# A change to a kernel

A Trainium2 kernel in raw Bass. Each change is traced through the code before it is run; then its result is given, and at the end why.

## The inputs

From the reference program:

~~~python
D_MODEL = 1024
BATCH = 1
SEQ = 256
DEPTH = 2
GRID_W = 64
CTX_LEN = 256
ROPE_BASE = 10000.0
LN_EPS = 1e-5
DEEPNORM_ALPHA = (2 * DEPTH) ** 0.25
DEEPNORM_BETA = (8 * DEPTH) ** -0.25
N_EVEN = (DEPTH + 1) // 2
N_ODD = DEPTH // 2
H_A = 4
DK_A = D_MODEL // 8
DV_A = D_MODEL // 8
CHUNK_A = 128
RET_EXP_FWD = 5.0
RET_EXP_BWD = 5.5
H_B = 4
DK_B = D_MODEL // 16
DV_B = D_MODEL // 8
GLA_RANK = 16
GLA_TAU = 16.0
CHUNK_B = 64
AB_SPLITS = (H_A * DK_A, H_A * DK_A, H_A * DV_A, H_A * DV_A,
             H_B * DK_B, H_B * DK_B, H_B * DV_B, H_B * DV_B, GLA_RANK, GLA_RANK)
AB_IN = sum(AB_SPLITS)
AB_OUT = H_A * DV_A + H_B * DV_B
H_C = 8
DH_C = D_MODEL // 16
DV_C = 2 * DH_C
Q_BLOCK = 128
C_SPLITS = (H_C * 2 * DH_C, H_C * 2 * DH_C, H_C * DV_C)
C_IN = sum(C_SPLITS)
C_OUT = H_C * DV_C
LAMBDA_STD = 0.1
N_GROUPS = 4
EXPERTS_PER_GROUP = 8
N_EXPERTS = N_GROUPS * EXPERTS_PER_GROUP
TOP_K_EXPERT = 2
D_EXPERT = D_MODEL // 2
MOE_BLOCK = 128
N_ODD_2 = DEPTH // 2
def setup_inputs(seed=0):
    out = dict(first_inputs(seed))
    for name, value in second_inputs(seed + 1).items():
        if name != "x":
            out[name + "_2"] = value
    return out
def setup_inputs(seed=0):
    import zlib
    import numpy as np
    out = dict(_drawn_inputs(seed))
    spreads = {}
    factors = {'ada_b': 7.418,
     'ln1_b': 3.44,
     'ln2_b': 3.356,
     'ab_w_lr_f': 7.678,
     'ab_b_lr_f': 24.279,
     'ab_w_lr_b': 6.684,
     'ab_b_lr_b': 8.0,
     'ab_gn_a': 8.0,
     'ab_gn_b': 8.0,
     'c_lq1': 7.359,
     'c_lk1': 6.981,
     'c_lq2': 8.0,
     'c_lk2': 6.637,
     'c_subln_g': 8.0,
     'moe_b_grp': 8.0,
     'moe_b_rexp': 8.0,
     'ctx_2': 4.907,
     'a_q_ln_g_2': 8.0,
     'a_kv_ln_g_2': 8.0,
     'a_w_uq_2': 2.962,
     'a_w_uk_2': 3.304,
     'a_q_norm_g_2': 8.0,
     'a_k_norm_g_2': 8.0,
     'b_conf_dw_b_2': 8.0,
     'b_conf_ln_g_2': 42.873,
     'b_conf_ln_b_2': 119.047,
     'norm2_g_2': 5.653}
    for name, (base, spread) in spreads.items():
        noise = np.random.default_rng([zlib.crc32(name.encode()), seed]).standard_normal(out[name].shape)
        drawn = base * np.exp(spread * noise) if base else spread * noise
        out[name] = jnp.asarray(drawn.astype(out[name].dtype))
    for name, factor in factors.items():
        out[name] = (out[name] * factor).astype(out[name].dtype)
    return out
~~~

## The kernel

This version passes the check below. Parts that the changes do not touch are left out, as marked.

~~~python
from contextlib import ExitStack
import math
import numpy as np
import concourse.bass as bass
# ... lines 5 to 10 stand in the diff
AX_X = mybir.AxisListType.X
P = 128
D = 1024
KT = D // P
SEQ = 256
T = 2 * SEQ
# ... lines 17 to 23 stand in the diff
NG, EPG = 4, 8
# ... lines 25 to 30 stand in the diff
    tok = np.arange(SEQ)
    inv = 10000.0 ** (-np.arange(quarter, dtype=np.float64) / quarter)
    row, col = (tok // 64)[:, None] * inv, (tok % 64)[:, None] * inv
# ... lines 34 to 76 left out
class Count:
    def __init__(self, sem):
        self.sem, self.base, self.total = sem, 0, 0
    def up(self, times=1):
        self.total += times
        return self.sem
    def at(self, k):
        return self.base + k
def dims(ap, *free):
    return bass.AP(tensor=ap.tensor, offset=ap.offset, ap=[list(ap.ap[0])] + [list(f) for f in free])
def rows_to_all(ap_row, n):
    return bass.AP(tensor=ap_row.tensor, offset=ap_row.offset, ap=[[0, P], [1, n]])
def build_program(nc, I, out, debug=None):
# ... lines 90 to 92 left out
class Program:
    def __init__(self, nc, ctx, I, out, debug):
        self.nc, self.I, self.out, self.debug = nc, I, out, debug
# ... lines 96 to 102 left out
        self.bank = [ctx.enter_context(nc.psum_tensor(f"bank{i}", [P, 512], F32)) for i in range(8)]
# ... lines 104 to 106 left out
        self.actT = sb("actT", KT * T)
# ... lines 108 to 110 left out
        self.stat = sb("stat", 512)
        self.pw = sb("pw", 64)
        self.arena = sb("arena", ARENA)
        self.ident = self.misc[:, 0:P]
        self.before = self.misc[:, P:2 * P]
        self.ones = self.misc[:, 2 * P:3 * P]
        self.iota = self.misc[:, 3 * P:4 * P]
# ... lines 118 to 122 left out
        self.act_done = count("act_done")
        self.dve_done = count("dve_done")
        self.pool_done = count("pool_done")
        self.params_in = count("params_in")
        self.dve_chain = count("dve_chain")
        self.act_chain = count("act_chain")
        self.pool_chain = count("pool_chain")
# ... lines 130 to 136 stand in the diff
        self.sent = 0
        self.used = 0
    def stage(self):
        for c in self.counts:
            c.base = c.total
        return self.nc.Block(no_gpsimd_drain=True)
    def linker(self, eng, chain):
        def link(ins):
            ins.then_inc(chain.up(), 1)
            eng.wait_ge(chain.sem, chain.total)
# ... lines 147 to 157 left out
        _, k, n = self.W[i]
        s = i % R
        return self.ring[:, s * SLOT:s * SLOT + k * n].rearrange("p (k n) -> p k n", k=k)
    def feed(self, sp, upto):
        while self.sent < min(upto, len(self.W)):
            i = self.sent
            if i >= R:
                sem, value = self.freed[i - R]
                sp.wait_ge(sem, value)
            sp.dma_start(self.slot(i), self.W[i][0]).then_inc(self.loaded[i % R], 16)
# ... lines 168 to 170 left out
    def frees(self, w, c):
        self.freed[w] = (c.sem, c.total)
# ... lines 173 to 175 left out
    def A(self, off, n):
        assert off + n <= ARENA, (off, n)
        return self.arena[:, off:off + n]
# ... lines 179 to 182 left out
        for ci, (ns, tiles, _) in enumerate(chunks):
# ... lines 184 to 217 left out
            def _(sp):
                self.feed(sp, self.used + R)
            if params:
                @block.gpsimd
                def _(pool):
                    self.load_params(pool, params)
# ... lines 224 to 242 left out
    def st_transpose(self, src, nt, put, prep=None, nb=KT, bw=P, scale=1.0):
        nc = self.nc
        G = -(-nb // 4)
# ... lines 246 to 262 left out
            def _(act):
                for n in range(0, len(groups), 2):
                    dst, bank = taken(act, n)
                    nc.scalar.activation(dst, bank, ACT.Copy, scale=scale)
# ... lines 267 to 314 left out
    def st_add_norm(self, y, nt, i_gate, g_row, b_row, buf, finish=None):
# ... lines 316 to 318 left out
            def _(pool):
                self.load_params(pool, [(buf[:, 0:D], rows_to_all(g_row, D)), (buf[:, D:2 * D], rows_to_all(b_row, D))])
                self.rstd(pool, nt, self.dve_done.at(1))
# ... lines 322 to 347 left out
            def _(dve):
                for half, v in enumerate(cvecs):
                    ins = nc.vector.tensor_copy(dims(self.scx[:, 64 * half:], [P, KT], [1, 64]),
                                                dims(self.cols[:, 8 * v:], [1, KT], [0, 64]))
                ins.then_inc(self.dve_done.up(), 1)
# ... lines 353 to 358 left out
        nc, I = self.nc, self.I
# ... lines 360 to 362 left out
            def _(sp):
                self.feed(sp, R)
# ... lines 365 to 376 left out
            def _(act):
                act.wait_ge(self.params_in.sem, self.params_in.at(64))
                nc.scalar.activation(self.stat[:, 0:32], self.cols[:, 0:32], ACT.Silu).then_inc(self.act_done.up(), 1)
                act.wait_ge(self.act_done.sem, self.act_done.at(1))
                nc.scalar.activation(self.cols[:, 0:32], self.stat[:, 0:32], ACT.Copy)
    def rope(self, link, view, n, step, width, quarter, cos, sin, tmp):
# ... lines 383 to 386 left out
        for k in range(2):
            part = lambda ap, s, off: dims(ap[:, off * quarter:], [s, n], [2 * quarter, m], [1, quarter])
# ... lines 389 to 392 left out
    def mixer_ab(self):
        nc, I = self.nc, self.I
        O, VA, G, QKB, VB, LRT, QBT, XX = 0, 4096, 6144, 10240, 12288, 14336, 14848, 16896
        A = self.A
# ... lines 397 to 400 left out
        def dest(c, t):
            off = [O + t * D, O + t * D + 512, VA + t * 512, G + t * D, QKB + t * 512, VB + t * 512,
# ... lines 403 to 409 left out
            def _(pool):
                self.load_params(pool, [(A(rope_at, 512).rearrange("p (t n) -> p t n", t=2),
                                         I["k_rope_a"].rearrange("(t p) n -> p t n", p=P))])
# ... lines 413 to 428 left out
            def _(sp):
                self.feed(sp, self.used + R)
# ... lines 431 to 447 left out
        with self.stage() as block:
            @block.gpsimd
            def _(pool):
                self.load_params(pool, [(A(TAB[2 * i], 2048), I["k_ret"][:, 2048 * i:2048 * (i + 1)]) for i in range(2)])
# ... lines 452 to 459 left out
            def att(h, n, j, t):
                off = 1536 * (h % 2) + 512 * n + SEQ * j + P * t
# ... lines 462 to 479 left out
                    mm.then_inc(self.sem["mix_done"].up(), 1)
            @block.vector
            def _(dve):
                dve.wait_ge(self.params_in.sem, self.params_in.at(32))
                for h in range(4):
                    dve.wait_ge(self.pe_done.sem, self.pe_done.at(h + 1))
                    if h >= 2:
                        dve.wait_ge(self.sem["mix_done"].sem, self.sem["mix_done"].at(h - 1))
                    for n in range(3):
                        off = 1536 * (h % 2) + 512 * n
# ... lines 490 to 493 left out
            def _(act):
                for h in range(4):
                    act.wait_ge(self.sem["mix_done"].sem, self.sem["mix_done"].at(h + 1))
                    nc.scalar.activation(dims(A(O + h * P, 1), [D, 4], [1, P]), self.bank[6 + h % 2][:, :],
                                         ACT.Copy).then_inc(self.act_done.up(), 1)
# ... lines 499 to 511 left out
            def _(pe):
                pe.wait_ge(self.params_in.sem, self.params_in.at(80))
                for t in range(4):
                    nc.tensor.matmul(self.bank[t][:, :], self.arena[0:32, LRT + t * P:LRT + (t + 1) * P],
                                     wlr(slice(0, 32), 0, 512), start=True, stop=True).then_inc(self.pe_done.up(), 1)
# ... lines 517 to 529 left out
            def _(act):
                act.wait_ge(self.dve_done.sem, self.dve_done.at(1))
                nc.scalar.activation(self.actT[:, 0:2048], self.actT[:, 0:2048], ACT.Exp, scale=-1.0).then_inc(self.act_done.up(), 1)
                act.wait_ge(self.act_done.sem, self.act_done.at(1))
                nc.scalar.activation(self.actT[:, 0:2048], self.actT[:, 0:2048], ACT.Ln, bias=1.0).then_inc(self.act_done.up(), 1)
# ... lines 535 to 541 left out
            def _(pool):
                self.load_params(pool, [(A(GN, 512), rows_to_all(I["ab_gn_a"][0], 512)), (A(GN + 512, 512), rows_to_all(I["ab_gn_b"][0], 512))])
                self.rstd(pool, 32, self.dve_done.at(1))
            @block.scalar
            def _(act):
                nc.scalar.activation(A(XX + 1024, 4096), A(G, 4096), ACT.Silu).then_inc(self.act_done.up(), 1)
# ... lines 548 to 572 left out
    def gla_pair(self, pair, at):
        nc, A = self.nc, self.A
        QT, KTb = at["QBT"] + pair * T, at["QBT"] + 2 * T + pair * T
        LA, GT, QD, KD, KTT, KTOK = at["LA"], at["GT"], at["QD"], at["KD"], at["KTT"], at["KTOK"]
        actT = self.actT
# ... lines 578 to 580 left out
        with self.stage() as block:
# ... lines 582 to 609 left out
            def _(dve):
                for n in range(6):
                    dve.wait_ge(self.act_done.sem, self.act_done.at(n + 1))
# ... lines 613 to 662 left out
        with self.stage() as block:
            @block.tensor
            def _(pe):
                for h in range(2):
                    for t in range(4):
                        bank, col = self.bank[2 * h + t // 2], t % 2 * P
# ... lines 669 to 687 left out
        I = self.I
# ... lines 689 to 692 left out
    def expert_sources(self, layer, e):
        I, H = self.I, DE // 2
        pick = lambda w: w[layer][bass.ds(e, 1), :, :]
        cols = lambda w, c: pick(w)[:, :, c * H:(c + 1) * H].rearrange("o (k p) n -> p (o k) n", p=P)
        rows = lambda w, c: pick(w)[:, c * H:(c + 1) * H, :].rearrange("o (k p) n -> p (o k) n", p=P)
        g, u, d = I["moe_w_gate"], I["moe_w_up"], I["moe_w_down"]
        return [(cols(g, 0), KT, H), (cols(g, 1), KT, H), (cols(u, 0), KT, H), (cols(u, 1), KT, H),
# ... lines 700 to 708 stand in the diff
        L, GL, GM, GI, GF, GE, ES, EM, EI, EF = [W0 + 160 * i for i in range(10)]
        TMP, C1, V = W0 + 1600, W0 + 1800, W0 + 1900
        self.OV = W0 + 2000
        X = AX_X
        with self.stage() as block:
            @block.gpsimd
            def _(pool):
                self.load_params(pool, [
# ... lines 717 to 728 stand in the diff
                for t in range(nt):
                    for k in range(KT):
                        mm = nc.tensor.matmul(self.bank[t][:, 0:36], tok(t, k), A(WR + 36 * k, 36), start=(k == 0), stop=(k == KT - 1))
# ... lines 732 to 739 left out
            def _(dve):
# ... lines 741 to 755 left out
                V_.tensor_tensor(dims(A(GE, 1), [4, nt], [1, NG]), dims(A(L, 1), [36, nt], [1, NG]),
                                 dims(A(GM, 1), [8, nt], [0, NG]), ALU.subtract).then_inc(self.dve_done.up(), 1)
# ... lines 758 to 771 left out
                V_.tensor_tensor(A(V, nt), dims(A(EM + 1, 1), [8, nt]), dims(A(EM, 1), [8, nt]), ALU.subtract).then_inc(self.dve_done.up(), 1)
# ... lines 773 to 778 left out
                for t in range(nt):
# ... lines 780 to 786 stand in the diff
                link(V_.reciprocal(A(C1, nt), A(C1, nt)))
# ... lines 788 to 800 left out
                for t in range(nt):
                    ins = V_.scalar_tensor_tensor(dims(A(RS + t, 1), [nt, NE]), self.bank[4][:, NE * t:NE * (t + 1)], 1.0,
                                                  A(M + NE * t, NE), ALU.add, ALU.mult)
# ... lines 804 to 813 stand in the diff
        PAIRS = NE // 2
        bank = self.bank
        def per_turn(name, n):
# ... lines 817 to 834 stand in the diff
            @block.tensor
            def _(pe):
                pe.wait_ge(self.dve_done.sem, self.dve_done.at(1))
                gather(0).then_inc(sm["gather_done"].up(), 1)
            @block.scalar
            def _(act):
                act.wait_ge(sm["gather_done"].sem, sm["gather_done"].at(1))
                nc.scalar.activation(xs(0), bank[2][:, :], ACT.Copy).then_inc(sm["xs_ready"].up(), 1)
        with self.stage() as block:
            gateup_done, b_gu = per_turn("gateup_done", 2)
# ... lines 845 to 850 stand in the diff
            ys_ready, b_ys = per_turn("ys_ready", 2)
            h_ready, b_h = per_turn("h_ready", 2)
            pick_ready, b_pk = per_turn("pick_ready", 2)
# ... lines 854 to 857 left out
            def slot_free(sp, j, e):
                if j == 3:
                    sp.wait_ge(gateup_done, e + b_gu + 1)
                elif j == 5:
                    sp.wait_ge(down_done, e + b_dn + 1)
                else:
                    sp.wait_ge(used4, e * 4 + (base_w + 1 + min(j, 3)))
# ... lines 865 to 881 left out
            def _(pe):
                def piece(j, i, p):
# ... lines 884 to 886 left out
                    _, k, n = self.expert_slots[j]
# ... lines 888 to 900 stand in the diff
                        for half in range(2):
                            for f in range(2):
                                mm = nc.tensor.matmul(bank[4 + half][64 * i:64 * i + 64, :], A(HT + 256 * i + S * (2 * j + f), S),
# ... lines 904 to 906 left out
                with pe.Fori(0, PAIRS) as p:
                    pe.wait_ge(xs_ready, p * 2 + b_xs)
# ... lines 909 to 911 left out
                    for n in range(2 * nt):
                        t, half = n // 2, n % 2
                        if n >= 2:
# ... lines 915 to 923 stand in the diff
                    pe.wait_ge(weigh_ready, p + (b_we + 1))
                    pe.wait_ge(added, p * (2 * nt) + (b_ad + 2 * nt))
# ... lines 926 to 943 stand in the diff
                    for half in range(2):
                        ins = nc.scalar.activation(self.arena[rows, YS + half * 512:YS + half * 512 + 512], bank[4 + half][rows, :], ACT.Copy)
# ... lines 946 to 963 stand in the diff
                    pick(2 * p + 1, 1).then_inc(pick_ready, 1)
# ... lines 965 to 974 left out
                    pick(2 * p + 2, 0).then_inc(pick_ready, 1)
                    h(1, p)
                    dve.wait_ge(turned, p + (b_tu + 1))
                    nc.vector.tensor_copy(A(Q, P * nt), bank[6][:, 0:P * nt]).then_inc(turn_out, 1)
        with self.stage() as block:
            @block.tensor
            def _(pe):
                for n in range(2 * nt):
                    nc.tensor.matmul(bank[n][:, :], A(Q + n // 2 * P, P), A(YS + n % 2 * 512, 512),
                                     start=True, stop=True).then_inc(self.pe_done.up(), 1)
            @block.vector
            def _(dve):
                for n in range(2 * nt):
                    dve.wait_ge(self.pe_done.sem, self.pe_done.at(n + 1))
                    y = A(Y + n * 512, 512)
                    nc.vector.tensor_tensor(y, y, bank[n][:, :], ALU.add)
        self.overflow(layer, nt)
        self.st_add_norm(y_t, nt, 5, I["ln2_g"][layer], I["ln2_b"][layer], A(YS, 2048))
    def overflow_tables(self, link, nt):
        nc, A, V_ = self.nc, self.A, self.nc.vector
        n_ob = self.n_overflow(nt)
        CNT, NB, CUM, EID, OFF, FIN = [self.OV + 32 * i for i in range(6)]
# ... lines 997 to 1013 left out
        self.OFF, self.FIN = OFF, FIN
    def n_overflow(self, nt):
# ... lines 1016 to 1025 stand in the diff
        def expert(eng, ob):
            return eng.value_load(A(FIN + 1, n_ob)[0:1, bass.ds(ob, 1)].bitcast(I32), min_val=0, max_val=NE - 1)
        with self.stage() as block:
            @block.sync
            def _(sp):
                there = blocks(sp)
                with sp.Fori(0, n_ob) as ob:
                    with sp.If(there > ob):
                        e = expert(sp, ob)
                        for j, (src, k, n) in enumerate(self.expert_sources(layer, e)):
# ... lines 1036 to 1060 stand in the diff
            @block.scalar
            def _(act):
# ... lines 1063 to 1075 stand in the diff
            @block.tensor
            def _(pe):
                there = blocks(pe)
# ... lines 1079 to 1104 stand in the diff
                            for half in range(2):
                                for f in range(2):
                                    mm = nc.tensor.matmul(bank[4 + half][0:64, :], A(HT + S * (2 * j + f), S), w[:, f, half * 512:(half + 1) * 512],
                                                          start=(j == 0 and f == 0), stop=(j == 1 and f == 1))
# ... lines 1109 to 1117 stand in the diff
            sm[k] for k in ("score_done", "max_done", "exp_done", "mix_done", "turned", "aT_ready", "o_done", "o_out"))
        prob = lambda i, c: A(P0 + (i % 2) * 1024 + c * 512, 512)
# ... lines 1120 to 1124 left out
        with self.stage() as block:
            @block.tensor
            def _(pe):
                def scores(i):
# ... lines 1129 to 1133 left out
                    mm.then_inc(score_done.up(), 1)
                def turn(i):
                    pe.wait_ge(mix_done.sem, mix_done.at(i + 1))
                    if i >= 2:
                        pe.wait_ge(aT_ready.sem, aT_ready.at(i - 1))
# ... lines 1139 to 1141 left out
                def values(i):
                    pe.wait_ge(aT_ready.sem, aT_ready.at(i + 1))
                    if i >= 2:
                        pe.wait_ge(o_out.sem, o_out.at(i - 1))
# ... lines 1146 to 1148 left out
                    mm.then_inc(o_done.up(), 1)
# ... lines 1150 to 1159 left out
            def _(dve):
                link = self.linker(dve, self.dve_chain)
                def maxima(i):
                    dve.wait_ge(score_done.sem, score_done.at(i + 1))
# ... lines 1164 to 1170 left out
                def mix(i):
                    dve.wait_ge(exp_done.sem, exp_done.at(i + 1))
                    if i >= 2:
                        dve.wait_ge(turned.sem, turned.at(i - 1))
                        dve.wait_ge(o_out.sem, o_out.at(i - 1))
                    rec = nc.vector.reciprocal(dims(small(i, REC), [1, ncomp]), dims(small(i, SUM), [1, ncomp]))
                    if ncomp == 1:
                        rec.then_inc(mix_done.up(), 1)
# ... lines 1179 to 1182 left out
                    nc.vector.scalar_tensor_tensor(mixed(i), prob(i, 0), small(i, REC), mixed(i), ALU.mult,
                                                   ALU.subtract).then_inc(mix_done.up(), 1)
# ... lines 1185 to 1190 left out
            def _(act):
                def exps(i):
                    act.wait_ge(max_done.sem, max_done.at(i + 1))
                    if i >= 2:
                        act.wait_ge(mix_done.sem, mix_done.at(i - 1))
# ... lines 1196 to 1200 left out
                def take_turned(i):
                    act.wait_ge(turned.sem, turned.at(i + 1))
                    if i >= 2:
                        act.wait_ge(o_done.sem, o_done.at(i - 1))
# ... lines 1205 to 1221 left out
            def _(pool):
                self.load_params(pool, [(buf[64 * (t % 2):64 * (t % 2) + 64, (t // 2) * D:(t // 2 + 1) * D],
                                         self.xres[0:64, t * D:(t + 1) * D]) for t in range(4)])
            @block.vector
            def _(dve):
                dve.wait_ge(self.params_in.sem, self.params_in.at(64))
                nc.vector.tensor_copy(self.xres[:, 0:2 * D], buf)
    def mixer_c(self):
        nc, I, A = self.nc, self.I, self.A
        QR, K, V, QT, KTT, O, XX = 0, 2048, 6144, 10240, 12288, 16384, 18432
# ... lines 1232 to 1242 left out
            def _(pool):
                self.load_params(pool, [(A(XX, 256).rearrange("p (t n) -> p t n", t=2), I["k_rope_c"].rearrange("(t p) n -> p t n", p=P))] +
                                 [(A(LQ + 512 * i, 512), rows_to_all(I[n][0].rearrange("h d -> (h d)"), 512))
                                  for i, n in enumerate(("c_lq1", "c_lk1", "c_lq2", "c_lk2"))])
# ... lines 1247 to 1263 left out
            def _(act):
                act.wait_ge(self.dve_done.sem, self.dve_done.at(1))
                nc.scalar.activation(A(LAM, 16), A(LAM, 16), ACT.Exp).then_inc(self.act_done.up(), 1)
# ... lines 1267 to 1277 left out
            def _(pool):
                self.load_params(pool, [(A(GN, D), rows_to_all(I["c_subln_g"][0], D))])
                self.rstd(pool, 16, self.dve_done.at(1))
# ... lines 1281 to 1295 left out
        nc, A = self.nc, self.A
        with self.stage() as block:
            @block.gpsimd
            def _(pool):
                self.load_params(pool, [(A(G, D), rows_to_all(g_row, D))])
                self.rstd(pool, nt, self.dve_done.at(1))
# ... lines 1302 to 1327 left out
        nc, A = self.nc, self.A
# ... lines 1329 to 1331 left out
            def _(pool):
                self.load_params(pool, [(A(G, width), rows_to_all(g_row, width))])
                self.rstd(pool, n, self.dve_done.at(1))
# ... lines 1335 to 1342 left out
    def mixer_mla(self):
        nc, I, A = self.nc, self.I, self.A
        CQ, KV, UF, CQT, CKT, QM, KM, VM = 0, 768, 1920, 2944, 3712, 4736, 6272, 9344
        QT, KTT, FT, O, XX = 11392, 13440, 17536, 19584, 20608
        Z = 0
        with self.stage() as block:
            @block.gpsimd
            def _(pool):
                self.load_params(pool, [(self.arena[0:64, Z + t * D:Z + (t + 1) * D],
                                         self.xres[64 * (t % 2):64 * (t % 2) + 64, (t // 2) * D:(t // 2 + 1) * D]) for t in range(4)] +
                    [(self.arena[64:128, Z:Z + 4 * D].rearrange("p (t d) -> p t d", t=4), I["ctx_2"][0].rearrange("(t p) d -> p t d", p=64))])
                pool.wait_ge(self.params_in.sem, self.params_in.at(80))
# ... lines 1355 to 1369 left out
            def _(dve):
                for t in range(4):
                    nc.vector.tensor_copy(dims(A(KM + 768 * t, 1), [96, 8], [1, 64]), dims(A(XX + 512 * t, 1), [64, 8], [1, 64]))
                    nc.vector.tensor_copy(dims(A(KM + 768 * t + 64, 1), [96, 8], [1, 32]), dims(A(KV + 288 * t + 256, 1), [0, 8], [1, 32]))
# ... lines 1374 to 1378 left out
            def _(pool):
                self.load_params(pool, [(A(XX, 128).rearrange("p (t n) -> p t n", t=2), I["k_rope_m"].rearrange("(t p) n -> p t n", p=P)),
                                        (A(DT, 1024), I["k_dft_tok"]), (A(DC, 256), I["k_dft_ch"])])
# ... lines 1382 to 1421 left out
    def plan_ffn(self, l):
        I, H = self.I, 256
# ... lines 1424 to 1430 left out
    def ffn(self, l):
        nc, I, A, bank, sm = self.nc, self.I, self.A, self.bank, self.sem
        Z, SG, H, TMP = 0, 2048, 3072, 4096
# ... lines 1434 to 1437 left out
        gateup_done, silu_done, h_ready, down_done = (sm[k] for k in ("gateup_done", "silu_done", "h_ready", "down_done"))
        with self.stage() as block:
# ... lines 1440 to 1474 left out
            def _(sp):
                self.feed(sp, self.used + R)
            @block.scalar
            def _(act):
                for j in range(n):
                    act.wait_ge(gateup_done.sem, gateup_done.at(j + 1))
                    if j >= 2:
                        act.wait_ge(h_ready.sem, h_ready.at(j - 1))
                    nc.scalar.activation(A(SG + 512 * (j % 2), 512), bank[2 * (j % 2)][:, :], ACT.Silu).then_inc(silu_done.up(), 1)
            @block.vector
            def _(dve):
                link = self.linker(dve, self.dve_chain)
                for j in range(n):
                    dve.wait_ge(silu_done.sem, silu_done.at(j + 1))
                    if j >= 2:
                        dve.wait_ge(down_done.sem, down_done.at(j - 1))
                    nc.vector.tensor_tensor(A(H + 512 * (j % 2), 512), A(SG + 512 * (j % 2), 512), bank[2 * (j % 2) + 1][:, :],
                                            ALU.mult).then_inc(h_ready.up(), 1)
# ... lines 1493 to 1497 left out
    def mixer_conv(self):
        nc, I, A, bank, actT = self.nc, self.I, self.A, self.bank, self.actT
        U, CB, SB_, CV, XC, SQ, RW, PC = 2048, 7168, 8400, 9600, 10624, 11648, 12672, 13200
# ... lines 1501 to 1505 left out
        with self.stage() as block:
# ... lines 1507 to 1527 left out
            def _(sp):
                self.feed(sp, self.used + R)
# ... lines 1530 to 1538 left out
            def _(act):
                for j in range(0, 10, 2):
                    act.wait_ge(self.pe_done.sem, self.pe_done.at(j + 1))
                    nc.scalar.activation(A(U + 512 * j, 512), bank[j % 6][:, :], ACT.Sigmoid if j == 2 else ACT.Copy).then_inc(self.act_done.up(), 1)
# ... lines 1543 to 1552 left out
        with self.stage() as block:
            @block.vector
            def _(dve):
# ... lines 1556 to 1563 left out
                for tap in range(31):
                    for c in range(4):
                        acc, x = A(CV + SEQ * c, SEQ), A(CB + CW * c + tap, SEQ)
# ... lines 1567 to 1574 stand in the diff
                        acc, x = A(SQ + SEQ * c, SEQ), A(SB_ + SW * c + tap, SEQ)
# ... lines 1576 to 1585 left out
                dve.wait_ge(self.pe_done.sem, self.pe_done.at(2))
# ... lines 1587 to 1593 stand in the diff
                for n, src in enumerate((CV, SQ)):
                    pe.wait_ge(self.dve_done.sem, self.dve_done.at(n + 1))
# ... lines 1596 to 1607 stand in the diff
        self.st_linear(lambda m, k: actT[:, k * T + m * P:k * T + m * P + P], [(2, [0, 1], 512)] * 2,
# ... lines 1609 to 1611 left out
        I = self.I
# ... lines 1613 to 1663 left out
    def store(self, nt):
        nc = self.nc
        with self.stage() as block:
            @block.sync
            def _(sp):
                rows = self.out[0] if not self.debug else self.out
                sp.dma_start(rows.rearrange("(t p) d -> p t d", p=P), self.xres[:, 0:nt * D].rearrange("p (t d) -> p t d", t=nt)).then_inc(self.sem["stored"].up(16), 16)
                sp.wait_ge(self.sem["stored"].sem, self.sem["stored"].at(16))
# ... lines 1672 to 1676 left out
    I = {n: nc.dram_tensor(n, a.shape, mybir.dt.from_np(a.dtype), kind="ExternalInput").ap() for n, a in arrays.items()}
# ... lines 1678 to 1681 left out
~~~

## The check

Each version is built for the chip and then run in the instruction-level simulator with its race detector on. The run must end, and the outputs must be finite and agree with the reference within bounds. A version can fail by a data race, a semaphore race, a deadlock, NaN or inf, wrong values, a read of memory that it has not written, or a refusal by the build. The simulator fills memory that was never written with NaN and refuses most reads of bytes that still belong to an earlier tile.

## Change 1, to the kernel above

~~~diff
--- before.py
+++ after.py
@@ -5,6 +5,7 @@
 from concourse import mybir
 from concourse.alu_op_type import AluOpType as ALU
 F32 = mybir.dt.float32
+BF16 = mybir.dt.bfloat16
 I32 = mybir.dt.int32
 U32 = mybir.dt.uint32
 ACT = mybir.ActivationFunctionType
@@ -17,7 +18,7 @@
 R = 6
 SLOT = 2048
 ARENA = 24192
-OVW = 15872
+OVW = 18176
 ALPHA = 4.0 ** 0.25
 LN_EPS = 1e-5
 RMS_EPS = 1e-6
@@ -25,6 +26,8 @@
 NE = NG * EPG
 DE = 512
 S = 64
+ZP = 4096
+MOE_BUFFERS = (10240, 11264, 11776, 12288, 12544, 13568, 14080, 14592, 15104, 15236)
 D_FF = 2816
 LAM_INIT = 0.8 - 0.6 * math.exp(-0.3)
 def rope_tables(head, quarter):
@@ -130,7 +133,7 @@
         self.sem = {n: count(n) for n in (
             "gateup_done", "silu_done", "h_ready", "gather_done", "xs_ready", "down_done", "pick_ready",
             "weigh_ready", "turned", "turn_out", "ys_ready", "sum_done", "added", "exp_done", "max_done",
-            "score_done", "mix_done", "aT_ready", "o_out", "o_done", "stored", "ov_loaded")}
+            "score_done", "h_turned", "hT_ready", "mix_done", "aT_ready", "o_out", "o_done", "stored", "ov_loaded")}
         self.ov = [([ctx.enter_context(nc.semaphore(f"ov{l}_weights{j}")) for j in range(6)],
                     *(ctx.enter_context(nc.semaphore(f"ov{l}_{n}")) for n in ("pe", "act", "dve"))) for l in range(2)]
         self.W = []
@@ -700,9 +703,11 @@
                 (rows(d, 0), 2, D), (rows(d, 1), 2, D)]
     def moe(self, layer, nt):
         nc, I, A, misc = self.nc, self.I, self.A, self.misc
-        Z, Y, YS, Q, PW, PK, XS, SG, HT = 0, 4096, 8192, 9216, 9728, 10240, 10752, 11776, 12288
-        RS, WT, WR, BL, M, W0 = 12800, 12932, 13100, 13400, 13440, 13568
+        Z, Y = 0, 0
+        YS, Q, PW, PK, XS, SG, HH, HT, RS, WT = MOE_BUFFERS
+        WR, BL, M, W0 = WT + 168, WT + 468, WT + 508, WT + 636
         z_t, y_t = (lambda t: A(Z + t * D, D)), (lambda t: A(Y + t * D, D))
+        part = lambda i: A(ZP + 2048 * i, nt * 512).bitcast(BF16)
         self.st_transpose(z_t, nt, self.put_pure, self.modulated(z_t, 3))
         def tok(t, k):
             return self.actT[:, k * T + t * P:k * T + (t + 1) * P]
@@ -717,12 +722,19 @@
                     (A(WR, 288).rearrange("p (k n) -> p k n", k=KT)[:, :, 0:NG], I["moe_w_grp"][layer].rearrange("(k p) n -> p k n", p=P)),
                     (A(WR, 288).rearrange("p (k n) -> p k n", k=KT)[:, :, NG:36], I["moe_w_rexp"][layer].rearrange("(k p) n -> p k n", p=P)),
                     (A(BL, NG), rows_to_all(I["moe_b_grp"][layer], NG)), (A(BL + NG, NE), rows_to_all(I["moe_b_rexp"][layer], NE))])
-            @block.scalar
-            def _(act):
+                pool.wait_ge(self.act_done.sem, self.act_done.at(1))
+                nc.gpsimd.tensor_tensor(A(Z, D * nt), A(Z, D * nt), part(0), ALU.subtract).then_inc(self.pool_done.up(), 1)
+                pool.wait_ge(self.act_done.sem, self.act_done.at(4))
+                nc.gpsimd.tensor_tensor(part(2), A(Z, D * nt), part(1), ALU.subtract)
+            @block.scalar
+            def _(act):
+                nc.scalar.activation(part(0), A(Z, D * nt), ACT.Copy).then_inc(self.act_done.up(), 1)
                 act.wait_ge(self.dve_done.sem, self.dve_done.at(1))
                 nc.scalar.activation(A(GE, 4 * nt), A(GE, 4 * nt), ACT.Exp).then_inc(self.act_done.up(), 1)
                 act.wait_ge(self.dve_done.sem, self.dve_done.at(2))
                 nc.scalar.activation(A(V, nt), A(V, nt), ACT.Exp).then_inc(self.act_done.up(), 1)
+                act.wait_ge(self.pool_done.sem, self.pool_done.at(1))
+                nc.scalar.activation(part(1), A(Z, D * nt), ACT.Copy).then_inc(self.act_done.up(), 1)
             @block.tensor
             def _(pe):
                 pe.wait_ge(self.params_in.sem, self.params_in.at(64))
@@ -780,7 +792,7 @@
                     ins = V_.tensor_tensor(dims(A(M + NE * t, 1), [EPG, NG], [1, EPG]), dims(A(GI + 4 * t, 1), [1, NG], [0, EPG]),
                                            dims(A(EM + 8 * t, 1), [0, NG], [1, EPG]), ALU.mult)
                 ins.then_inc(self.dve_done.up(), 1)
-                dve.wait_ge(self.act_done.sem, self.act_done.at(2))
+                dve.wait_ge(self.act_done.sem, self.act_done.at(3))
                 V_.tensor_reduce(A(C1, nt), dims(A(GE, 1), [4, nt], [1, NG]), X, ALU.add)
                 link(V_.tensor_scalar(A(C1 + 8, nt), A(V, nt), 1.0, None, ALU.add))
                 link(V_.tensor_tensor(A(C1, nt), A(C1, nt), A(C1 + 8, nt), ALU.mult))
@@ -804,10 +816,9 @@
                 link(ins)
                 link(V_.tensor_scalar(A(RS, NE * nt), A(RS, NE * nt), 1.0, None, ALU.subtract))
                 self.overflow_tables(link, nt)
-        pk = lambda i: A(PK + 256 * i, S * nt)
+        pk = lambda i: A(PK + 128 * i, 128).bitcast(BF16)[:, 0:S * nt]
         xs = lambda i: A(XS + 512 * i, 512)
-        xs_k = lambda i, k: A(XS + 512 * i + S * k, S)
-        sg, ht = (lambda i: A(SG + 256 * i, 256)), (lambda i: A(HT + 256 * i, 256))
+        rows_of = lambda off, i, n: self.arena[64 * i:64 * i + 64, off:off + n]
         sm = self.sem
         start = self.used
         base_w = self.weights_used.total
@@ -817,18 +828,15 @@
             sm[name].up(n * PAIRS)
             return sm[name].sem, sm[name].base
         def pick(e, i):
-            return nc.vector.tensor_tensor(dims(A(PK + 256 * i, 1), [S, nt], [1, S]), dims(self.iota, [0, nt], [1, S]),
+            return nc.vector.tensor_tensor(pk(i).rearrange("p (t s) -> p t s", t=nt), dims(self.iota, [0, nt], [1, S]),
                                            dims(A(RS, 33 * nt)[:, bass.ds(e * nt, nt)], [1, nt], [0, S]), ALU.is_equal)
         def gather(i):
-            for k in range(KT):
-                for t in range(nt):
-                    mm = nc.tensor.matmul(bank[2 + i][:, S * k:S * (k + 1)], z_t(t)[:, k * P:(k + 1) * P],
-                                          A(PK + 256 * i + S * t, S), start=(t == 0), stop=(t == nt - 1))
-            return mm
+            return self.gather_slots(nt, part, pk(i))
         with self.stage() as block:
             @block.vector
             def _(dve):
                 nc.vector.memset(A(Y, D * nt), 0.0)
+                nc.vector.memset(A(HH, 512), 0.0)
                 nc.vector.memset(A(YS, D), 0.0).then_inc(sm["ys_ready"].up(), 1)
                 nc.vector.memset(A(Q, 512), 0.0).then_inc(sm["turn_out"].up(), 1)
                 pick(0, 0).then_inc(self.dve_done.up(), 1)
@@ -845,6 +853,8 @@
             down_done, b_dn = per_turn("down_done", 2)
             gather_done, b_ga = per_turn("gather_done", 2)
             turned, b_tu = per_turn("turned", 1)
+            h_turned, b_ht = per_turn("h_turned", 2)
+            hT_ready, b_hT = per_turn("hT_ready", 2)
             sum_done, b_su = per_turn("sum_done", 2 * nt)
             xs_ready, b_xs = per_turn("xs_ready", 2)
             silu_done, b_si = per_turn("silu_done", 2)
@@ -888,13 +898,13 @@
                     return self.ring[:, s * SLOT:(s + 1) * SLOT].rearrange("p (k n) -> p k n", k=k)
                 def gateup(i, p):
                     for j in range(4):
-                        w = piece(j, i, p)
-                        for f in range(2):
-                            col = 256 * (j // 2) + S * (2 * (j % 2) + f)
-                            for k in range(KT):
-                                mm = nc.tensor.matmul(bank[i][:, col:col + S], w[:, k, f * P:(f + 1) * P], xs_k(i, k),
-                                                      start=(k == 0), stop=(k == KT - 1))
+                        mm = self.gateup_piece(i, j, piece(j, i, p), XS + 512 * i)
                         mm.then_inc(used4 if j < 3 else gateup_done, 1)
+                def turn_h(i, p):
+                    pe.wait_ge(h_ready, p * 2 + (b_h + 1 + i))
+                    for f in range(4):
+                        mm = nc.tensor.transpose(bank[3][:, f * P:(f + 1) * P], A(HH + f * P, P), self.ident)
+                    mm.then_inc(h_turned, 1)
                 def down(i, p):
                     for j in range(2):
                         w = piece(4 + j, i, p)
@@ -915,9 +925,10 @@
                             pe.wait_ge(added, p * (2 * nt) + (b_ad + n - 1))
                         nc.tensor.matmul(bank[6 + half][:, :], A(Q + t * P, P), A(YS + half * 512, 512),
                                          start=True, stop=True).then_inc(sum_done, 1)
+                    turn_h(0, p)
                     pe.wait_ge(pick_ready, p * 2 + (b_pk + 1))
                     gather(1).then_inc(gather_done, 1)
-                    pe.wait_ge(h_ready, p * 2 + (b_h + 1))
+                    pe.wait_ge(hT_ready, p * 2 + (b_hT + 1))
                     down(0, p)
                     pe.wait_ge(xs_ready, p * 2 + (b_xs + 1))
                     gateup(1, p)
@@ -926,18 +937,23 @@
                     for t in range(nt):
                         mm = nc.tensor.transpose(bank[6][:, t * P:(t + 1) * P], A(PW + t * P, P), self.ident)
                     mm.then_inc(turned, 1)
+                    turn_h(1, p)
                     pe.wait_ge(pick_ready, p * 2 + (b_pk + 2))
                     gather(0).then_inc(gather_done, 1)
-                    pe.wait_ge(h_ready, p * 2 + (b_h + 2))
+                    pe.wait_ge(hT_ready, p * 2 + (b_hT + 2))
                     down(1, p)
             @block.scalar
             def _(act):
                 def silu(i, p):
                     act.wait_ge(gateup_done, p * 2 + (b_gu + 1 + i))
-                    nc.scalar.activation(sg(i), bank[i][:, 0:256], ACT.Silu).then_inc(silu_done, 1)
+                    nc.scalar.activation(rows_of(SG, i, 512), bank[0][64 * i:64 * i + 64, :], ACT.Silu).then_inc(silu_done, 1)
+                def take_h(i, p):
+                    act.wait_ge(h_turned, p * 2 + (b_ht + 1 + i))
+                    nc.scalar.activation(A(HT + 256 * i, 256).rearrange("p (f s) -> p f s", f=4),
+                                         dims(bank[3][:, S * i:], [P, 4], [1, S]), ACT.Copy).then_inc(hT_ready, 1)
                 def take_xs(i, p, n):
                     act.wait_ge(gather_done, p * 2 + (b_ga + n))
-                    nc.scalar.activation(xs(i), bank[2 + i][:, :], ACT.Copy).then_inc(xs_ready, 1)
+                    nc.scalar.activation(xs(i), bank[2][:, :], ACT.Copy).then_inc(xs_ready, 1)
                 def take_ys(i, p):
                     act.wait_ge(down_done, p * 2 + (b_dn + 1 + i))
                     rows = slice(64 * i, 64 * i + 64)
@@ -946,18 +962,21 @@
                     ins.then_inc(ys_ready, 1)
                 with act.Fori(0, PAIRS) as p:
                     silu(0, p)
+                    take_h(0, p)
                     take_xs(1, p, 1)
                     take_ys(0, p)
                     silu(1, p)
+                    take_h(1, p)
                     take_xs(0, p, 2)
                     take_ys(1, p)
             @block.vector
             def _(dve):
                 def h(i, p):
                     dve.wait_ge(silu_done, p * 2 + (b_si + 1 + i))
-                    nc.vector.tensor_tensor(ht(i), sg(i), bank[i][:, 256:512], ALU.mult).then_inc(h_ready, 1)
+                    nc.vector.tensor_tensor(rows_of(HH, i, 512), rows_of(SG, i, 512), bank[1][64 * i:64 * i + 64, :],
+                                            ALU.mult).then_inc(h_ready, 1)
                 def weigh(i, e):
-                    return nc.vector.tensor_tensor(dims(A(PW + S * i, 1), [P, nt], [1, S]), dims(A(PK + 256 * i, 1), [S, nt], [1, S]),
+                    return nc.vector.tensor_tensor(dims(A(PW + S * i, 1), [P, nt], [1, S]), pk(i).rearrange("p (t s) -> p t s", t=nt),
                                                    dims(A(WT, 33 * nt)[:, bass.ds(e * nt, nt)], [1, nt], [0, S]), ALU.mult)
                 with dve.Fori(0, PAIRS) as p:
                     dve.wait_ge(gather_done, p * 2 + b_ga)
@@ -1016,10 +1035,12 @@
         return 2 * nt * P // (S + 1)
     def overflow(self, layer, nt):
         nc, A, bank = self.nc, self.A, self.bank
-        Z, Y, YS, Q, PW, PK, XS, SG, HT, RS, WT = 0, 4096, 8192, 9216, 9728, 10240, 10752, 11776, 12288, 12800, 12932
+        YS, Q, PW, PK, XS, SG, HH, HT, RS, WT = MOE_BUFFERS
+        Y, pick = 0, A(PK, 128).bitcast(BF16)[:, 0:S * nt]
+        part = lambda i: A(ZP + 2048 * i, nt * 512).bitcast(BF16)
         OFF, FIN, n_ob = self.OFF, self.FIN, self.n_overflow(nt)
         ld, pe_ov, act_ov, dve_ov = self.ov[layer]
-        piece = lambda j: self.arena[:, OVW + (j % 4) * SLOT:OVW + (j % 4 + 1) * SLOT]
+        piece = lambda j: A(OVW + j % 4 * SLOT, SLOT) if j % 4 < 2 else self.actT[:, (j % 4 - 2) * SLOT:(j % 4 - 1) * SLOT]
         rank = lambda e: dims(A(RS, 33 * nt)[:, bass.ds(e * nt, nt)], [1, nt])
         def blocks(eng):
             return eng.value_load(A(FIN, 1)[0:1, :].bitcast(I32), min_val=0, max_val=n_ob)
@@ -1036,25 +1057,26 @@
                             if j == 0:
                                 sp.wait_ge(dve_ov, ob * 4 + 1)
                             if j == 4:
-                                sp.wait_ge(pe_ov, ob * 5 + 2)
+                                sp.wait_ge(pe_ov, ob * 6 + 2)
                             sp.dma_start(piece(j).rearrange("p (k n) -> p k n", k=k), src).then_inc(ld[j], 16)
             @block.vector
             def _(dve):
                 there = blocks(dve)
+                nc.vector.memset(A(PW, P * nt), 0.0)
                 with dve.Fori(0, n_ob) as ob:
                     with dve.If(there > ob):
                         e = expert(dve, ob)
-                        nc.vector.tensor_tensor(A(SG + 256, nt), rank(e), dims(A(OFF, n_ob)[:, bass.ds(ob, 1)], [0, nt]),
+                        nc.vector.tensor_tensor(A(PK + 128, nt), rank(e), dims(A(OFF, n_ob)[:, bass.ds(ob, 1)], [0, nt]),
                                                 ALU.subtract).then_inc(dve_ov, 1)
                         dve.wait_ge(dve_ov, ob * 4 + 1)
-                        nc.vector.tensor_tensor(dims(A(PK, 1), [S, nt], [1, S]), dims(self.iota, [0, nt], [1, S]),
-                                                dims(A(SG + 256, nt), [1, nt], [0, S]), ALU.is_equal).then_inc(dve_ov, 1)
+                        nc.vector.tensor_tensor(pick.rearrange("p (t s) -> p t s", t=nt), dims(self.iota, [0, nt], [1, S]),
+                                                dims(A(PK + 128, nt), [1, nt], [0, S]), ALU.is_equal).then_inc(dve_ov, 1)
                         dve.wait_ge(dve_ov, ob * 4 + 2)
-                        nc.vector.tensor_tensor(dims(A(PW, 1), [P, nt], [1, S]), dims(A(PK, 1), [S, nt], [1, S]),
+                        nc.vector.tensor_tensor(dims(A(PW, 1), [P, nt], [1, S]), pick.rearrange("p (t s) -> p t s", t=nt),
                                                 dims(A(WT, 33 * nt)[:, bass.ds(e * nt, nt)], [1, nt], [0, S]), ALU.mult).then_inc(dve_ov, 1)
                         dve.wait_ge(act_ov, ob * 4 + 2)
-                        nc.vector.tensor_tensor(A(HT, 256), A(SG, 256), bank[0][:, 256:512], ALU.mult).then_inc(dve_ov, 1)
-                        dve.wait_ge(pe_ov, ob * 5 + 5)
+                        nc.vector.tensor_tensor(self.arena[0:64, HH:HH + 512], self.arena[0:64, SG:SG + 512], bank[1][0:64, :], ALU.mult).then_inc(dve_ov, 1)
+                        dve.wait_ge(pe_ov, ob * 6 + 6)
                         for n in range(2 * nt):
                             y = A(Y + n * 512, 512)
                             nc.vector.tensor_tensor(y, y, bank[n][:, :], ALU.add)
@@ -1063,13 +1085,16 @@
                 there = blocks(act)
                 with act.Fori(0, n_ob) as ob:
                     with act.If(there > ob):
-                        act.wait_ge(pe_ov, ob * 5 + 1)
+                        act.wait_ge(pe_ov, ob * 6 + 1)
                         nc.scalar.activation(A(XS, 512), bank[2][:, :], ACT.Copy).then_inc(act_ov, 1)
-                        act.wait_ge(pe_ov, ob * 5 + 2)
-                        nc.scalar.activation(A(SG, 256), bank[0][:, 0:256], ACT.Silu).then_inc(act_ov, 1)
-                        act.wait_ge(pe_ov, ob * 5 + 3)
-                        nc.scalar.activation(self.arena[0:64, Q:Q + P * nt], bank[6][0:64, 0:P * nt], ACT.Copy).then_inc(act_ov, 1)
-                        act.wait_ge(pe_ov, ob * 5 + 4)
+                        act.wait_ge(pe_ov, ob * 6 + 2)
+                        nc.scalar.activation(self.arena[0:64, SG:SG + 512], bank[0][0:64, :], ACT.Silu).then_inc(act_ov, 1)
+                        act.wait_ge(pe_ov, ob * 6 + 3)
+                        nc.scalar.activation(A(Q, P * nt), bank[6][:, 0:P * nt], ACT.Copy)
+                        act.wait_ge(pe_ov, ob * 6 + 4)
+                        nc.scalar.activation(A(HT, 256).rearrange("p (f s) -> p f s", f=4), dims(bank[3][:, 0:], [P, 4], [1, S]),
+                                             ACT.Copy).then_inc(act_ov, 1)
+                        act.wait_ge(pe_ov, ob * 6 + 5)
                         for half in range(2):
                             ins = nc.scalar.activation(self.arena[0:64, YS + half * 512:YS + half * 512 + 512], bank[4 + half][0:64, :], ACT.Copy)
                         ins.then_inc(act_ov, 1)
@@ -1079,26 +1104,21 @@
                 with pe.Fori(0, n_ob) as ob:
                     with pe.If(there > ob):
                         pe.wait_ge(dve_ov, ob * 4 + 2)
-                        for k in range(KT):
-                            for t in range(nt):
-                                mm = nc.tensor.matmul(bank[2][:, S * k:S * (k + 1)], A(Z + t * D + k * P, P), A(PK + S * t, S),
-                                                      start=(t == 0), stop=(t == nt - 1))
-                        mm.then_inc(pe_ov, 1)
+                        self.gather_slots(nt, part, pick).then_inc(pe_ov, 1)
                         pe.wait_ge(act_ov, ob * 4 + 1)
                         for j in range(4):
                             pe.wait_ge(ld[j], ob * 16 + 16)
-                            w = piece(j).rearrange("p (k n) -> p k n", k=KT)
-                            for f in range(2):
-                                col = 256 * (j // 2) + S * (2 * (j % 2) + f)
-                                for k in range(KT):
-                                    mm = nc.tensor.matmul(bank[0][:, col:col + S], w[:, k, f * P:(f + 1) * P], A(XS + S * k, S),
-                                                          start=(k == 0), stop=(k == KT - 1))
+                            mm = self.gateup_piece(0, j, piece(j).rearrange("p (k n) -> p k n", k=KT), XS)
                         mm.then_inc(pe_ov, 1)
                         pe.wait_ge(dve_ov, ob * 4 + 3)
                         for t in range(nt):
                             mm = nc.tensor.transpose(bank[6][:, t * P:(t + 1) * P], A(PW + t * P, P), self.ident)
                         mm.then_inc(pe_ov, 1)
                         pe.wait_ge(dve_ov, ob * 4 + 4)
+                        for f in range(4):
+                            mm = nc.tensor.transpose(bank[3][:, f * P:(f + 1) * P], A(HH + f * P, P), self.ident)
+                        mm.then_inc(pe_ov, 1)
+                        pe.wait_ge(act_ov, ob * 4 + 3)
                         for j in range(2):
                             pe.wait_ge(ld[4 + j], ob * 16 + 16)
                             w = piece(4 + j).rearrange("p (k n) -> p k n", k=2)
@@ -1109,9 +1129,20 @@
                         mm.then_inc(pe_ov, 1)
                         pe.wait_ge(act_ov, ob * 4 + 4)
                         for n in range(2 * nt):
-                            mm = nc.tensor.matmul(bank[n][:, :], self.arena[0:64, Q + n // 2 * P:Q + n // 2 * P + P],
-                                                  self.arena[0:64, YS + n % 2 * 512:YS + n % 2 * 512 + 512], start=True, stop=True)
+                            mm = nc.tensor.matmul(bank[n][:, :], A(Q + n // 2 * P, P), A(YS + n % 2 * 512, 512), start=True, stop=True)
                         mm.then_inc(pe_ov, 1)
+    def gather_slots(self, nt, part, pick):
+        for k in range(KT):
+            for n in range(3 * nt):
+                i, t = n % 3, n // 3
+                mm = self.nc.tensor.matmul(self.bank[2][:, S * k:S * (k + 1)], part(i)[:, t * D + k * P:t * D + (k + 1) * P],
+                                           pick[:, S * t:S * (t + 1)], start=(n == 0), stop=(n == 3 * nt - 1))
+        return mm
+    def gateup_piece(self, i, j, w, xs):
+        for k in range(KT):
+            mm = self.nc.tensor.matmul(self.bank[j // 2][64 * i:64 * i + 64, 256 * (j % 2):256 * (j % 2) + 256],
+                                       self.A(xs + S * k, S), w[:, k, :], start=(k == 0), stop=(k == KT - 1))
+        return mm
     def st_attention(self, n, ncomp, operands, value, scale, dv, out_at, P0, lam=None):
         nc, A, sm, bank = self.nc, self.A, self.sem, self.bank
         score_done, max_done, exp_done, mix_done, turned, aT_ready, o_done, o_out = (
@@ -1567,8 +1598,6 @@
                         ins = V_.tensor_scalar(acc, x, par(c, 0), par(c, 34), ALU.mult, ALU.add) if tap == 0 else \
                             V_.scalar_tensor_tensor(acc, x, par(c, tap), acc, ALU.mult, ALU.add)
                     link(ins)
-                V_.engine_nop
-                V_.tensor_copy(self.stat[:, 0:1], self.stat[:, 0:1]) if False else None
                 V_.memset(self.stat[:, 0:1], 0.0).then_inc(self.dve_done.up(), 1)
                 for tap in range(3):
                     for c in range(4):
@@ -1587,7 +1616,8 @@
                 for b in range(2):
                     ins = V_.tensor_scalar(A(CV + 512 * b, 512), bank[2 + b][:, :], RMS_EPS, None, ALU.add)
                 ins.then_inc(self.dve_done.up(), 1)
-                dve.wait_ge(self.pool_done.sem, self.pool_done.at(1))
+                dve.wait_ge(self.act_done.sem, self.act_done.at(1))
+                link(V_.reciprocal(A(CV, 1024), A(CV, 1024)))
                 V_.tensor_tensor(A(XC, 1024), A(XC, 1024), A(CV, 1024), ALU.mult).then_inc(self.dve_done.up(), 1)
             @block.tensor
             def _(pe):
@@ -1596,12 +1626,10 @@
                     for b in range(2):
                         mm = nc.tensor.matmul(bank[2 * n + b][:, :], self.mean_of, A(src + 512 * b, 512), start=True, stop=True)
                     mm.then_inc(self.pe_done.up(), 1)
-            @block.gpsimd
-            def _(pool):
-                pool.wait_ge(self.dve_done.sem, self.dve_done.at(3))
-                nc.gpsimd.tensor_tensor(A(CV, 1024), A(CV, 1024), dims(self.pw[:, 0:], [0, 1024]), ALU.pow).then_inc(self.pool_done.up(), 1)
-            @block.scalar
-            def _(act):
+            @block.scalar
+            def _(act):
+                act.wait_ge(self.dve_done.sem, self.dve_done.at(3))
+                nc.scalar.activation(A(CV, 1024), A(CV, 1024), ACT.Sqrt).then_inc(self.act_done.up(), 1)
                 act.wait_ge(self.dve_done.sem, self.dve_done.at(4))
                 for c in range(4):
                     nc.scalar.activation(actT[:, c * T:c * T + SEQ], A(XC + SEQ * c, SEQ), ACT.Silu, bias=par(c, 36), scale=par(c, 35))
~~~

### Trace

1. The hunks in order.
 - BF16 name; OVW 15872 to 18176; ZP = 4096; the MOE_BUFFERS offsets.
 - Semaphores `h_turned` and `hT_ready`.
 - `moe` offsets: Z = Y = 0; `part(i)` as bf16 views.
 - Router stage: two Pool subtractions, two ACT copies, act_done renumbered; the DVE wait goes from at(2) to at(3).
 - `pk` becomes bf16; `gather` uses bank 2 only; HH is memset.
 - Pair loop: gate in bank 0, up in bank 1, 64 rows per expert; `turn_h` through bank 3; `take_h`.
 - `overflow`: pieces 2 and 3 in actT, pe_ov five to six per block, PW memset, full-height Q and YS.
 - Helpers `gather_slots` and `gateup_piece`.
 - Conv: dead lines removed; Pool pow replaced by ACT Sqrt plus DVE reciprocal.

2. Layout at nt = 4, in fp32 columns. Z/Y is 0–4096. Parts are 4096–6144, 6144–8192 and 8192–10240. YS is 10240–11264, Q to 11776, PW to 12288, PK to 12544, XS to 13568, SG to 14080, HH to 14592, HT to 15104. RS has 132 columns, to 15236 = WT. WR = 15404 and ends at 15692; BL = 15704 ends at 15740; M = 15744 ends at 15872 = W0. OV = 17872, and six tables of 32 end at 18064, below OVW = 18176. Two pieces end at 22272, below 24192. actT has 8·512 = 4096 columns, exactly two pieces. No overlap except Z with Y, which is intended, among these arena ranges.

3. Router split. ACT's increments are now part(0) 1, GE exp 2, V exp 3, part(1) 4. DVE needs both exps, and `self.act_done.at(3)` covers them. Pool waits for 1 before overwriting Z; ACT waits pool_done 1 before reading the residual; Pool waits for 4 before part(2). No cycle arises: DVE never waits for Pool in the printed lines, and ACT's part(1) comes after both exps. The router matmuls read `tok`, which is actT, so changing Z does not alter them. All Pool operands are in SBUF, which the engine may use.

4. Does anything order part(2) with the next stage? `nc.gpsimd.tensor_tensor(part(2), ...)` has no increment, and `stage` returns `nc.Block(no_gpsimd_drain=True)`. Next, DVE does `memset(A(Y, D * nt), 0.0)` over Z, and PE reads part(2) after `dve_done.at(1)` alone. The Trainium skill, on PSUM, says an increment on a sequencer-only instruction is not a completion signal, while a drain is. If the block's close omits every Pool drain, this is a race on both Z and part(2). What the close still emits for Pool is not printed; the flag may drop only a separate queue drain beside the barrier. This is left as the open risk.

5. Gather. For each k, 3·nt = 12 bf16 products accumulate into 64 fp32 columns of bank 2: lhsT is [128,128] and rhs `pick` is [128,64], both bf16. A later k's start clears only bits of groups that have already closed. Three bf16 terms keep the fp32 value closely, and 0/1 picks are exact in bf16. PK holds 256 bf16 in 128 words per expert, which fits.

6. Bank 2 is now shared by gather(0) and gather(1). At p = 0 PE waits `xs_ready, p * 2 + b_xs` at the top, so ACT has emptied bank 2 before gather(1). Before gateup(1) it waits for one more, so take_xs(1) is over before gather(0). Trips 7 and 15 follow the same two waits. Closed.

7. gateup_piece. Pieces 0 and 1 fill columns 0–255 and 256–511 of bank 0; pieces 2 and 3 do the same in bank 1. Output rows are 64i to 64i+63, operands 128×64 and 128×256. Expert 0 uses quadrants 0 and 1, expert 1 quadrants 2 and 3, so their accumulation bits stay apart. silu reads bank 0 after gateup_done; h reads SG and bank 1 in the same rows. h has one PSUM tensor input, as the Trainium skill's PSUM page requires, and one SBUF input.

8. turn_h reads all of HH. At p = 0, i = 0, rows 64–127 hold the added memset, so no NaN enters. h(1,p) writes those rows only after gateup(1,p), which PE issues after turn_h(0,p); the TensorE page states that matmuls complete in program order. h(0,p+1) likewise follows gateup(0,p+1), after turn_h(1,p). take_h picks columns 64i within each 128-column block, so HT block f matches `S * (2 * j + f)` in down.

9. Bank 3: turn_h(1,p) comes after the wait `hT_ready ... + 1`, and turn_h(0,p+1) after `+ 2`. At the last trip, p = 15, the targets are base + 31 and base + 32, and both increments arrive. HT(i) is rewritten only after a later turn_h, hence after down(i) has read it.

10. Could the earlier h_ready wait deadlock? PE now waits h_ready 1 before gather(1). ACT's silu(0) needs only gateup(0). DVE's place for h(0,p) is in left-out lines, but it printed pick(2p+1,1) earlier and pick(2p+2,0) later, and all sums are issued before turn_h(0). ACT's take_h(0) precedes take_xs(1), matching PE's order. For i = 1, DVE runs h(1) before its `turned` wait, and PE transposes PW before turn_h(1). No printed wait closes a cycle.

11. Overflow counts. PE: gather 1, gate/up 2, PW turn 3, HH turn 4, down 5, combine 6. ACT: XS 1, SG 2, HT 3, YS 4. DVE: 4. SP waits `pe_ov, ob * 6 + 2` before refilling pieces 0 and 1; DVE waits 6 before adding. Block 0 uses 1–6, block 7 uses 43–48, and block 14, the last of 15, uses 85–90. Q loses its own increment, but ACT is strict FIFO per the skill and PE waits for act_ov 4 before combining.

12. Are the full-height operands defined? The memset zeroes PW's columns 64–127 of each tile, so Q rows 64–127 become zero; YS rows 64–127 hold the pair loop's finite output. HH rows 64–127 hold finite earlier values. actT's last printed reader in this layer is the router, a stage earlier. SP's first load also waits on dve_ov 1. Closed.

13. Conv. Lines removed with Pool: its wait dve_done 3, its pow, and DVE's pool_done wait. ACT now takes dve_done 3, does Sqrt in place and raises act_done 1; DVE waits for it, links the reciprocal, multiplies, and raises dve_done 4, which ACT awaits. The skill recommends a reciprocal with Sqrt, and its measured Sqrt error on [1,2) is at most 58 ULP. The removed `engine_nop` line called nothing.

14. Weighing. The offsets, bank hand-overs and the renumbered counts all close. The riskiest access is part(2), with Z beneath it: only the end of the stage orders it, through a block whose Pool drain is switched off. A data race would come first if that close does not cover compute. Taking the stage close as the barrier between engines, the forecast is a pass, with real doubt.

Verdict before the run: it passes the check (chance of passing: 57 in 100).

### Result

The version failed with a data race.

~~~text
RaceCondition: Single-core race (core 0)
WRITE(arena) without proper synchronization with prior op READ(arena) which is Pool instruction #35, but this WRITE is only synchronized with Pool instructions through #34.
Prior Instruction I-2158 :  PL TensorTensor wait:S[act_done]>=42 out=[dt.bfloat16@arena_set+16384:[[48384, 128], [1, 4096]]] in=[dt.float32@arena_set:[[24192, 128], [1, 4096]], dt.bfloat16@arena_set+12288:[[48384, 128], [1, 4096]]] op=AluOpType.subtract 
Current Instruction I-2364 : DVE Memset out=[dt.float32@arena_set:[[24192, 128], [1, 4096]]] mode=Const constant=0 
~~~

## Trying a fix

Step 4 found this. Pool #35, waiting S[act_done]>=42, is the `part(2)` subtraction reading Z; DVE Memset I-2364 is ordered only through #34. The repair must signal #35's completion and hold DVE before it overwrites Z; `dve_done.at(1)` then covers PE's `part(2)` reads.

~~~diff
--- before.py
+++ after.py
@@ -726,5 +726,5 @@
                 nc.gpsimd.tensor_tensor(A(Z, D * nt), A(Z, D * nt), part(0), ALU.subtract).then_inc(self.pool_done.up(), 1)
                 pool.wait_ge(self.act_done.sem, self.act_done.at(4))
-                nc.gpsimd.tensor_tensor(part(2), A(Z, D * nt), part(1), ALU.subtract)
+                nc.gpsimd.tensor_tensor(part(2), A(Z, D * nt), part(1), ALU.subtract).then_inc(self.pool_done.up(), 1)
             @block.scalar
             def _(act):
@@ -836,4 +836,5 @@
             @block.vector
             def _(dve):
+                dve.wait_ge(self.pool_done.sem, self.pool_done.at(0))
                 nc.vector.memset(A(Y, D * nt), 0.0)
                 nc.vector.memset(A(HH, 512), 0.0)
~~~

`stage` sets the base to the total, so `at(0)` in the next stage counts both Pool subtractions. DVE's memset follows them, and its later `dve_done` increment carries that order to PE. The second increment comes after ACT's wait for the first, through `act_done` 4, so that wait is not raced. No space changes. What remains is a fault in the left-out lines or the overflow path that the first race hid. Chance of passing: 80 in 100.

The patched version passed the check.

The run confirms that the race is gone and that no second fault showed in the simulator; the patched version was not run on a chip. The patch cures the fault and keeps the whole change. What it gives up is only the freedom of DVE's next-stage work, the memsets and `pick(0, 0)`, to start beside the Pool subtraction. The increment and the wait were tested together.

## Why change 1 failed

The rule is that the overwrite must be ordered after the completion of the last read. The GPSIMD page of the Trainium skill places that completion at the instruction's semaphore: it gates whatever waits on it.

Before the change Y began at 4096, clear of Z, and the router stage's printed Pool code only loaded parameters.

On a chip (not run) nothing printed holds the memset back from an unfinished Pool read, so Z could be zeroed under it and the third bf16 term be wrong.

The trace in hindsight. Step 4 found the exact pair, quoted the unsignalled subtraction and the memset, and then left it open as depending on how the block closes. Step 14 settled it the wrong way by "Taking the stage close as the barrier between engines", an assumption with no printed line behind it. The printed `no_gpsimd_drain=True`, the missing increment and the GPSIMD page's statement on completion all pointed to a race. The other Pool subtraction in this change does carry an increment that ACT waits for, as `pool_done` at 1 shows; the patched version gives the second one the same treatment.

Step 2's "No overlap except Z with Y, which is intended" accepted the alias without asking what orders Z's last reader before Y's first write. Step 3 checked Pool's waits and not who waits for its last instruction. Step 12 put the router "a stage earlier" than the overflow; three printed stages lie between them, which does not alter its conclusion.

To carry over. When a change lays a new buffer over one that another engine still reads, find what signals that the last read is complete and what makes the first overwrite wait for it; a block made with `no_gpsimd_drain=True` did not supply that order here.
